# Using the second PSUM bank of each accumulator in the two-layer block, so that paired projections no longer wait for each other's evacuation

A Trainium2 kernel in raw Bass, reviewed for correctness before it was run.

## The reference

~~~python
import math
import jax, jax.numpy as jnp
from jax import lax
import numpy as np
D_MODEL = 1024
BATCH = 1
SEQ = 512
DEPTH = 1
CHUNK = 64
N_META = 16
N_HEADS = 8
HEAD_DIM = 64
V_HEAD_DIM = 2 * HEAD_DIM
ATT_QK = N_HEADS * 2 * HEAD_DIM
ATT_V = N_HEADS * V_HEAD_DIM
CONV_CH = D_MODEL
CONV_K = 31
D_FF = 2816
FFN_CONV_K = 3
QB = 128
NEG_INF = -1e30
IN_COLS = 2 * ATT_QK + ATT_V + 2 * CONV_CH + 2 * D_MODEL
def _rms(x, w, eps=1e-6):
    xf = x.astype(jnp.float32)
    y = xf * lax.rsqrt(jnp.mean(xf * xf, axis=-1, keepdims=True) + eps)
    return (y * w.astype(jnp.float32)).astype(x.dtype)
def _layernorm(x, w, b, eps=1e-5):
    xf = x.astype(jnp.float32)
    mu = jnp.mean(xf, axis=-1, keepdims=True)
    xc = xf - mu
    y = xc * lax.rsqrt(jnp.mean(xc * xc, axis=-1, keepdims=True) + eps)
    return (y * w.astype(jnp.float32) + b.astype(jnp.float32)).astype(x.dtype)
def _causal_dwconv(x, w, b):
    k, c = w.shape
    y = lax.conv_general_dilated(
        x, w[:, None, :].astype(x.dtype), window_strides=(1,), padding=[(k - 1, 0)],
        dimension_numbers=('NWC', 'WIO', 'NWC'), feature_group_count=c)
    return y + b.astype(x.dtype)
def _diff_attention(q, k, v, lam, cid):
    b, lp = q.shape[0], q.shape[1]
    nblk = lp // QB
    qf = q.astype(jnp.float32) * (HEAD_DIM ** -0.5)
    kf = k.astype(jnp.float32)
    vf = v.astype(jnp.float32)
    def block(i):
        start = i * QB
        qb = lax.dynamic_slice_in_dim(qf, start, QB, axis=1)
        qc = lax.dynamic_slice_in_dim(cid, start, QB, axis=0)
        s = jnp.einsum('bqhmd,bkhmd->bhmqk', qb, kf)
        mask = cid[None, :] <= qc[:, None]
        p = jax.nn.softmax(jnp.where(mask, s, NEG_INF), axis=-1)
        a = p[:, :, 0] - lam * p[:, :, 1]
        return jnp.einsum('bhqk,bkhe->bqhe', a, vf)
    o = lax.map(block, jnp.arange(nblk))
    return jnp.moveaxis(o, 0, 1).reshape(b, lp, N_HEADS, V_HEAD_DIM)
def first_inputs(seed: int = 0) -> dict:
    key = jax.random.key(seed)
    ks = jax.random.split(key, 24)
    f32 = jnp.float32
    nrm = lambda k, shape, scale: (jax.random.normal(k, shape, f32) * scale)
    gain = lambda k, shape: 1.0 + 0.05 * jax.random.normal(k, shape, f32)
    L = DEPTH
    return {
        "x": nrm(ks[0], (BATCH, SEQ, D_MODEL), 1.0),
        "meta_tokens": nrm(ks[1], (N_META, D_MODEL), 0.5),
        "norm_mix_w": gain(ks[2], (L, D_MODEL)),
        "w_in": nrm(ks[3], (L, D_MODEL, IN_COLS), D_MODEL ** -0.5),
        "lambda_q1": nrm(ks[4], (L, HEAD_DIM), 0.1),
        "lambda_k1": nrm(ks[5], (L, HEAD_DIM), 0.1),
        "lambda_q2": nrm(ks[6], (L, HEAD_DIM), 0.1),
        "lambda_k2": nrm(ks[7], (L, HEAD_DIM), 0.1),
        "subln_w": gain(ks[8], (L, V_HEAD_DIM)),
        "conv_dw_w": nrm(ks[9], (L, CONV_K, CONV_CH), CONV_K ** -0.5),
        "conv_dw_b": nrm(ks[10], (L, CONV_CH), 0.02),
        "conv_ln_w": gain(ks[11], (L, CONV_CH)),
        "conv_ln_b": nrm(ks[12], (L, CONV_CH), 0.02),
        "w_conv_out": nrm(ks[13], (L, CONV_CH, D_MODEL), CONV_CH ** -0.5),
        "w_out": nrm(ks[14], (L, D_MODEL, D_MODEL), D_MODEL ** -0.5),
        "norm_ffn_w": gain(ks[15], (L, D_MODEL)),
        "w_up": nrm(ks[16], (L, D_MODEL, 2 * D_FF), D_MODEL ** -0.5),
        "ffn_dw_w": nrm(ks[17], (L, FFN_CONV_K, 2 * D_FF), FFN_CONV_K ** -0.5),
        "ffn_dw_b": nrm(ks[18], (L, 2 * D_FF), 0.02),
        "w_down": nrm(ks[19], (L, D_FF, D_MODEL), D_FF ** -0.5),
        "norm_final_w": gain(ks[20], (D_MODEL,)),
    }
def first_block(x, meta_tokens, norm_mix_w, w_in, lambda_q1, lambda_k1, lambda_q2, lambda_k2,
              subln_w, conv_dw_w, conv_dw_b, conv_ln_w, conv_ln_b, w_conv_out, w_out,
              norm_ffn_w, w_up, ffn_dw_w, ffn_dw_b, w_down, norm_final_w):
    b, s, d = x.shape
    total = s + N_META
    lp = ((total + QB - 1) // QB) * QB
    meta = jnp.broadcast_to(meta_tokens[None].astype(x.dtype), (b, N_META, d))
    h = jnp.concatenate([meta, x], axis=1)
    h = jnp.pad(h, ((0, 0), (0, lp - total), (0, 0)))
    pos = jnp.arange(lp)
    cid = jnp.where(pos < N_META, 0, (pos - N_META) // CHUNK + 1)
    splits = [ATT_QK, 2 * ATT_QK, 2 * ATT_QK + ATT_V,
              2 * ATT_QK + ATT_V + 2 * CONV_CH, 2 * ATT_QK + ATT_V + 2 * CONV_CH + D_MODEL]
    for l in range(DEPTH):
        lambda_init = 0.8 - 0.6 * math.exp(-0.3 * l)
        n = _rms(h, norm_mix_w[l])
        z = n @ w_in[l]
        q, k, v, glu, g_att, g_conv = jnp.split(z, splits, axis=-1)
        lam = (jnp.exp(jnp.sum(lambda_q1[l].astype(jnp.float32) * lambda_k1[l].astype(jnp.float32)))
               - jnp.exp(jnp.sum(lambda_q2[l].astype(jnp.float32) * lambda_k2[l].astype(jnp.float32)))
               + lambda_init)
        q = q.reshape(b, lp, N_HEADS, 2, HEAD_DIM)
        k = k.reshape(b, lp, N_HEADS, 2, HEAD_DIM)
        v = v.reshape(b, lp, N_HEADS, V_HEAD_DIM)
        o = _diff_attention(q, k, v, lam, cid)
        y_att = (_rms(o, subln_w[l]) * (1.0 - lambda_init)).reshape(b, lp, ATT_V).astype(h.dtype)
        u = glu[..., :CONV_CH] * jax.nn.sigmoid(glu[..., CONV_CH:])
        u = _causal_dwconv(u, conv_dw_w[l], conv_dw_b[l])
        u = jax.nn.silu(_layernorm(u, conv_ln_w[l], conv_ln_b[l]))
        y_conv = u @ w_conv_out[l]
        m = jax.nn.sigmoid(g_att) * y_att + jax.nn.sigmoid(g_conv) * y_conv
        h = h + m @ w_out[l]
        n2 = _rms(h, norm_ffn_w[l])
        up = _causal_dwconv(n2 @ w_up[l], ffn_dw_w[l], ffn_dw_b[l])
        gate, val = jnp.split(up, 2, axis=-1)
        h = h + (jax.nn.silu(gate) * val) @ w_down[l]
    out = _rms(h, norm_final_w)
    return out[:, N_META:N_META + s]
DEPTH_2 = 2
EXPAND = 2
D_MIX = EXPAND * D_MODEL
D_CONV = D_MIX // 2
D_RET = D_MIX - D_CONV
CONV_GROUPS = 8
CONV_K_2 = 3
RET_HEADS = 8
RET_HEAD_DIM = D_RET // RET_HEADS
CHUNK_2 = 128
ROPE_BASE = 10000.0
NORM_EPS = 1e-6
IN_COLS_2 = 4 * D_CONV + 4 * D_RET
def rms_norm(x, g, eps=NORM_EPS):
    xf = x.astype(jnp.float32)
    y = xf * lax.rsqrt(jnp.mean(xf * xf, axis=-1, keepdims=True) + eps)
    return (y * g.astype(jnp.float32)).astype(x.dtype)
def rotary_tables(positions):
    half = RET_HEAD_DIM // 2
    inv_freq = 1.0 / (ROPE_BASE ** (jnp.arange(half, dtype=jnp.float32) / half))
    ang = positions.astype(jnp.float32)[..., None] * inv_freq
    return jnp.cos(ang)[:, :, None, :], jnp.sin(ang)[:, :, None, :]
def apply_rotary(x, cos, sin):
    xf = x.astype(jnp.float32)
    x1, x2 = jnp.split(xf, 2, axis=-1)
    return jnp.concatenate([x1 * cos - x2 * sin, x2 * cos + x1 * sin], axis=-1).astype(x.dtype)
def causal_depthwise_conv(u, w):
    c = u.shape[-1]
    return lax.conv_general_dilated(
        u, w.astype(u.dtype)[:, None, :], window_strides=(1,), padding=[(CONV_K_2 - 1, 0)],
        dimension_numbers=("NWC", "WIO", "NWC"), feature_group_count=c)
def retention_chunkwise(q, k, v, log_gamma):
    b, s, h, dh = q.shape
    n = s // CHUNK_2
    q = q.reshape(b, n, CHUNK_2, h, dh)
    k = k.reshape(b, n, CHUNK_2, h, dh) * (dh ** -0.5)
    v = v.reshape(b, n, CHUNK_2, h, dh)
    idx = jnp.arange(CHUNK_2, dtype=jnp.float32)
    diff = idx[:, None] - idx[None, :]
    causal = diff >= 0
    decay = jnp.where(causal[None], jnp.exp(log_gamma[:, None, None] * jnp.where(causal, diff, 0.0)[None]), 0.0)
    scores = jnp.einsum("bnihd,bnjhd->bnhij", q, k).astype(jnp.float32) * decay
    intra = jnp.einsum("bnhij,bnjhe->bnihe", scores, v.astype(jnp.float32))
    k_w = jnp.exp((CHUNK_2 - 1 - idx)[:, None] * log_gamma[None, :])
    kv = jnp.einsum("bnjhd,bnjhe->nbhde", k.astype(jnp.float32) * k_w[:, :, None],
                    v.astype(jnp.float32))
    chunk_decay = jnp.exp(CHUNK_2 * log_gamma)[None, :, None, None]
    def step(state, kv_n):
        return chunk_decay * state + kv_n, state
    init = jnp.zeros((b, h, dh, dh), jnp.float32)
    _, prev = lax.scan(step, init, kv)
    q_w = jnp.exp((idx + 1.0)[:, None] * log_gamma[None, :])
    cross = jnp.einsum("bnihd,nbhde->bnihe", q.astype(jnp.float32) * q_w[:, :, None], prev)
    return (intra + cross).reshape(b, s, h, dh)
def second_inputs(seed: int = 0) -> dict:
    key = jax.random.key(seed)
    kx, kp, kn1, kw1, kc, kw2, kn2 = jax.random.split(key, 7)
    x = jax.random.normal(kx, (BATCH, SEQ, D_MODEL), jnp.float32)
    offsets = jax.random.randint(kp, (BATCH, 1), 0, 1024, dtype=jnp.int32)
    positions = offsets + jnp.arange(SEQ, dtype=jnp.int32)[None, :]
    pre_norm = 1.0 + 0.05 * jax.random.normal(kn1, (DEPTH_2, D_MODEL), jnp.float32)
    w_in = jax.random.normal(kw1, (DEPTH_2, D_MODEL, IN_COLS_2), jnp.float32) * D_MODEL ** -0.5
    conv_w = jax.random.normal(kc, (DEPTH_2, CONV_K_2, D_CONV), jnp.float32) * CONV_K_2 ** -0.5
    w_out = jax.random.normal(kw2, (DEPTH_2, D_MIX, D_MODEL), jnp.float32) * D_MIX ** -0.5
    post_norm = 1.0 + 0.05 * jax.random.normal(kn2, (DEPTH_2, D_MODEL), jnp.float32)
    return {"x": x, "positions": positions, "pre_norm": pre_norm, "w_in": w_in,
            "conv_w": conv_w, "w_out": w_out, "post_norm": post_norm}
def second_block(x, positions, pre_norm, w_in, conv_w, w_out, post_norm):
    b, s, _ = x.shape
    cos, sin = rotary_tables(positions)
    log_gamma = jnp.log1p(-jnp.exp2(-5.0 - jnp.arange(RET_HEADS, dtype=jnp.float32)))
    cuts = [D_CONV, 2 * D_CONV, 3 * D_CONV, 4 * D_CONV,
            4 * D_CONV + D_RET, 4 * D_CONV + 2 * D_RET, 4 * D_CONV + 3 * D_RET]
    for layer in range(DEPTH_2):
        h = rms_norm(x, pre_norm[layer])
        proj = jnp.einsum("bsd,dp->bsp", h, w_in[layer])
        c_b, c_c, c_x, c_z, r_q, r_k, r_v, r_z = jnp.split(proj, cuts, axis=-1)
        y_conv = c_b * causal_depthwise_conv(c_c * c_x, conv_w[layer])
        y_conv = y_conv * jax.nn.silu(c_z)
        q = apply_rotary(r_q.reshape(b, s, RET_HEADS, RET_HEAD_DIM), cos, sin)
        k = apply_rotary(r_k.reshape(b, s, RET_HEADS, RET_HEAD_DIM), cos, sin)
        v = r_v.reshape(b, s, RET_HEADS, RET_HEAD_DIM)
        ret = retention_chunkwise(q, k, v, log_gamma)
        ret = ret * lax.rsqrt(jnp.mean(ret * ret, axis=-1, keepdims=True) + NORM_EPS)
        y_ret = ret.reshape(b, s, D_RET).astype(h.dtype) * jax.nn.silu(r_z)
        mix = jnp.concatenate([y_conv.astype(h.dtype), y_ret], axis=-1)
        out = jnp.einsum("bse,ed->bsd", mix, w_out[layer])
        x = x + rms_norm(out, post_norm[layer]).astype(x.dtype)
    return x
def setup_inputs(seed=0):
    out = dict(first_inputs(seed))
    for name, value in second_inputs(seed + 1).items():
        if name != "x":
            out[name + "_2"] = value
    return out
def reference(
    x, meta_tokens, norm_mix_w, w_in, lambda_q1, lambda_k1, lambda_q2, lambda_k2, subln_w,
    conv_dw_w, conv_dw_b, conv_ln_w, conv_ln_b, w_conv_out, w_out, norm_ffn_w, w_up, ffn_dw_w,
    ffn_dw_b, w_down, norm_final_w, positions_2, pre_norm_2, w_in_2, conv_w_2, w_out_2,
    post_norm_2,
):
    x = first_block(
        x, meta_tokens, norm_mix_w, w_in, lambda_q1, lambda_k1, lambda_q2, lambda_k2, subln_w,
        conv_dw_w, conv_dw_b, conv_ln_w, conv_ln_b, w_conv_out, w_out, norm_ffn_w, w_up,
        ffn_dw_w, ffn_dw_b, w_down, norm_final_w,
    )
    return second_block(
        x, positions_2, pre_norm_2, w_in_2, conv_w_2, w_out_2, post_norm_2,
    )
_drawn_inputs = setup_inputs
def setup_inputs(seed=0):
    import zlib
    import numpy as np
    out = dict(_drawn_inputs(seed))
    spreads = {}
    factors = {'conv_ln_b': 3.718}
    for name, (base, spread) in spreads.items():
        noise = np.random.default_rng([zlib.crc32(name.encode()), seed]).standard_normal(out[name].shape)
        drawn = base * np.exp(spread * noise) if base else spread * noise
        out[name] = __import__('jax').numpy.asarray(drawn.astype(out[name].dtype))
    for name, factor in factors.items():
        out[name] = (out[name] * factor).astype(out[name].dtype)
    return out
~~~

## The kernel before

This version passed the check below.

Parts that the change does not touch are left out, as marked.

~~~python
import concourse.bass as bass
from concourse import mybir
from contextlib import ExitStack
P = 128
D = 1024
KT = D // P
SEQ = 512
META = 16
T1 = META + SEQ
ROW = 576
LOW = 256
HIGH = T1 - LOW
CW = 256
NQT = SEQ // P
HD = 64
CHUNK = 64
TAPS = 31
PAD = TAPS - 1
DFF = 2816
FT = DFF // P
FTAPS = 3
FPAD = FTAPS - 1
LAYERS = 2
RH = 8
LAMBDA_INIT = 0.2
NEG = -1e30
TWO_PI = 6.283185307179586
# ... lines 28 to 30 left out
ROUND = 12582912.0
PI_MAX = 3.1415925
B_GLU, B_ATT, B_CO, B_WO, B_FF, B_LAY = 0, 4, 14, 16, 18, 35
LAY_B = 20
LAY_F = 36
FF_B = 6
C_DW, C_FW = 0, 256
C_FB = C_FW + 132
C_SUB = C_FB + 44
C_V = 512
V_CB, V_LW, V_LB, V_MIX, V_FFN, V_PRE, V_ADD = [C_V + 8 * n for n in range(6)] + [C_V + 56]
C_C2 = C_V + 80
ST_MIX, ST_HEADS, ST_LN, ST_FFN, ST_LAY = 0, 1, 5, 6, 7
LAY_ST = 6
LAY_BC = 2
ST_END = ST_LAY + LAYERS * LAY_ST
BC_END = ST_LAY + LAYERS * LAY_BC
KINDS = [None, 0, 1, 2, 3]
UNITS = 10
SM_STEPS = 2 * (2 + 3 * 3 + 7)
G_TAPS = 10
A_TAPS = TAPS - G_TAPS
def build(nc, io, out):
    fp32, f32r, i32 = mybir.dt.float32, mybir.dt.float32r, mybir.dt.int32
    ALU, ACT, AX = mybir.AluOpType, mybir.ActivationFunctionType, mybir.AxisListType
# ... lines 56 to 64 left out
    with ctx:
        def sb(name, shape, dt=fp32, at=None):
            return (at or ctx).enter_context(nc.sbuf_tensor(name, shape, dt))
        def sem(name):
            return ctx.enter_context(nc.semaphore(name))
# ... lines 70 to 146 left out
        acc = [ctx.enter_context(nc.psum_tensor(f"acc{j}", [P, 2, 512], fp32)) for j in range(2)]
        sc = ctx.enter_context(nc.psum_tensor("sc", [P, 2, 512], fp32))
        tr = ctx.enter_context(nc.psum_tensor("tr", [P, 2, 512], fp32))
# ... lines 150 to 237 left out
        def _(pool):
# ... lines 239 to 271 left out
            power(ST_FFN, 5)
            pool.memset(z[:, :, 0:FPAD], 0.0).then_inc(s["pads_done"], 1)
            for half in range(2):
                for jj in range(2):
                    pool.wait_ge(evac[jj], 2 * B_LAY - 1 + 2 * half)
                pool.memset(h[:, half * 4:half * 4 + 4, META:], 0.0).then_inc(s["h_zero"], 1)
            with pool.Fori(0, LAYERS) as l:
                power(l * LAY_ST + ST_LAY, 4)
                power(l * LAY_ST + ST_LAY + 1, 4)
                pool.wait_ge(s["st_pow"], l * LAY_ST + ST_LAY + 2)
                for hh in range(2):
                    pool.tensor_tensor(pp2[:, 4 * hh:4 * hh + 4], pw[:, 0:4], pw[:, 0:4], ALU.mult).then_inc(s["pp"], 1)
                    pool.tensor_copy(pp[:, 4 * hh:4 * hh + 4], pw[:, 0:4]).then_inc(s["pp"], 1)
                with pool.Fori(0, 4) as i:
                    pool.wait_ge(s["st_var"], l * LAY_ST + i + ST_LAY + 3)
                    pool.tensor_tensor(pw[:, 0:8], var[:, 0:8], minus_half[:, 0:8], ALU.pow).then_inc(s["pwh"], 1)
                    pool.wait_ge(s["pwh"], l * 4 + i + 1)
                    pool.wait_ge(s["pp"], l * 4 + 4)
                    pool.tensor_tensor(pw[:, 0:8], pw[:, 0:8], pp[:, :], ALU.mult).then_inc(s["st_pow"], 1)
            power(ST_END, 4)
        @block.tensor
        def _(pe):
            def tile(j, jj, f, b, x_hi_, x_lo_, width, kt=KT, k0=0, start=True, stop=True,
                     ready=None, part=None):
                ks = range(kt) if part is None else part
                if ks[0] == 0:
                    if jj == 0:
                        pe.wait_ge(lo_full[j], b + 1)
                    if start:
                        pe.wait_ge(evac[jj], f + 1)
                pieces = [(0, 0, width, 0)] if width <= 512 else [(0, 0, LOW, 512 - LOW), (1, LOW, HIGH, 0)]
                for k in ks:
                    if ready is not None:
                        pe.wait_ge(s[ready[0]], ready[1] + k + 1)
                    passes = ((w_hi, x_lo_), (w_hi, x_hi_), (w_lo, x_hi_))
                    for p, (w, x) in enumerate(passes):
                        for bank, c, n, at_ in pieces:
                            last = pe.matmul(acc[jj][:, bank, at_:at_ + n], w[j][:, k, jj * P:(jj + 1) * P],
                                             x[:, k0 + k, c:c + n],
                                             start=start and k == 0 and p == 0,
                                             stop=stop and k == kt - 1 and p == 2)
                return last
            def steps_in_turn(kt):
                return [(jj, [k]) for k in range(5) for jj in range(2)] + [(0, range(5, kt)), (1, range(5, kt))]
            def steps_last_late(kt):
                return [(jj, ks) for ks in (range(kt - 2), range(kt - 2, kt)) for jj in range(2)]
            def chunk(j, b, f, x_hi_, x_lo_, width, kt=KT, ready=None, steps=None):
                for jj, ks in steps(kt) if steps else ((0, range(kt)), (1, range(kt))):
                    last = tile(j, jj, f, b, x_hi_, x_lo_, width, kt, ready=None if jj else ready, part=ks)
                    if ks[-1] == kt - 1:
                        last.then_inc(acc_full[jj], 1)
            def token_sums(r, srcs, last_col):
                blocks = [q * P for q in range(NQT)] + ([last_col] if last_col else [])
# ... lines 325 to 376 left out
            with pe.Fori(0, 4) as i:
                b1 = i * 2 + B_ATT + 1
                f1 = i * 4 + 2 * B_ATT + 2
                def v_block(q):
# ... lines 381 to 391 left out
                    if q >= NQT - 1:
                        last.then_inc(acc_full[jj], 1)
                done = [0]
                def fill(n):
                    for x in range(done[0], done[0] + n):
                        c, jj, k = x // (2 * KT), x // KT % 2, x % KT
                        last = tile((1, 0, 1)[c], jj, f1 + 1 + c, b1 + (c + 1) // 2, n_hi, n_lo, T1, part=[k])
                        if k == KT - 1:
                            last.then_inc(acc_full[jj], 1)
                    done[0] += n
                unit0 = i * UNITS
                def scores(uu):
# ... lines 404 to 426 left out
                    last.then_inc(s["s_full"], 1)
                def turn(uu):
                    kind = KINDS[uu % 5]
                    a = e[:, uu % 2, 0]
# ... lines 431 to 486 left out
            def g_conv(a, b):
                for x in range(a, b):
                    j, jj, k = x // (2 * KT), x // KT % 2, x % KT
                    last = tile(j, jj, 2 * B_CO - 2 + j, B_CO - 1, n_hi, n_lo, T1, part=[k])
                    if k == KT - 1:
                        last.then_inc(acc_full[jj], 1)
            pe.wait_ge(s["rb_full"], ST_HEADS + 4)
            pe.wait_ge(s["mean_all"], KT + 1)
# ... lines 495 to 522 left out
            def feed_forward(b0, f0, g0, n, kt):
                with pe.Fori(0, n) as i:
                    for j in range(2):
                        chunk(j, i + b0, i * 2 + f0 + j, n_hi, n_lo, T1, ready=("n_full", KT) if j == 0 else None,
                              steps=None if j else steps_in_turn)
                with pe.Fori(0, 2) as i:
                    for j in range(2):
                        chunk(j, i + (b0 + n), i * 2 + (f0 + 2 * n) + j, m_hi, m_lo, SEQ, kt,
                              ready=("gl_full", g0) if j == 0 else None, steps=None if j else steps_last_late)
            with pe.Fori(0, 2) as g:
                feed_forward(g * FF_B + B_FF, g * (2 * FF_B) + 2 * B_FF, g * KT, 4, KT)
            pe.wait_ge(s["pos_f"], 1)
            pe.matmul(sc[:, 0, 0:SEQ], ones[0:1, 0:1].to_broadcast([1, P]), sin[0:1, :], start=True,
                      stop=True).then_inc(s["pos_full"], 1)
            feed_forward(B_FF + 2 * FF_B, 2 * (B_FF + 2 * FF_B), 2 * KT, 3, FT - 2 * KT)
            pe.wait_ge(s["pos_done"], 1)
            with pe.Fori(0, LAYERS) as l:
                b_l = l * LAY_B + B_LAY
                f_l = l * LAY_F + 2 * B_LAY
                st_l = l * LAY_ST + ST_LAY
                bc_l = l * LAY_BC + ST_LAY
                pe.wait_ge(s["ss_full"], l * (2 * KT) + 3 * KT)
                token_sums(None, [ssum], 0)
                broadcast(st_l, [tr], 0)
                tile(0, 0, f_l, b_l, s_hi, s_lo, SEQ, ready=("n_full", l * KT + 2 * KT)).then_inc(acc_full[0], 1)
                tile(0, 1, f_l, b_l, s_hi, s_lo, SEQ, part=range(0, 6))
                pe.wait_ge(s["ss_full"], l * (2 * KT) + 4 * KT)
                token_sums(None, [ssum], 0)
                tile(0, 1, f_l, b_l, s_hi, s_lo, SEQ, part=range(6, KT)).then_inc(acc_full[1], 1)
                tile(1, 0, f_l + 1, b_l, s_hi, s_lo, SEQ).then_inc(acc_full[0], 1)
                broadcast(st_l + 1, [tr], 0)
                tile(1, 1, f_l + 1, b_l, s_hi, s_lo, SEQ).then_inc(acc_full[1], 1)
                with pe.Fori(0, 4) as i:
                    b1, f1 = b_l + i * 2, f_l + i * 4
                    hd0 = l * 8 + i * 2
                    pe.wait_ge(lo_full[0], b1 + 2)
                    for q in range(NQT):
                        jj = q // 2
                        if q % 2 == 0:
                            pe.wait_ge(evac[jj], f1 + 3)
                        for k in range(KT):
                            for p, (x, w) in enumerate(((s_lo, w_hi), (s_hi, w_hi), (s_hi, w_lo))):
                                last = pe.matmul(acc[jj][:, 0, (q % 2) * CW:(q % 2 + 1) * CW],
                                                 x[:, k, q * P:(q + 1) * P], w[0][:, k, :],
                                                 start=k == 0 and p == 0, stop=k == KT - 1 and p == 2)
                        if q % 2:
                            last.then_inc(acc_full[jj], 1)
                    def z_steps(a, b):
                        for x in range(a, b):
                            last = tile(1, x // KT, f1 + 3, b1 + 1, s_hi, s_lo, SEQ, part=[x % KT])
                            if x % KT == KT - 1:
                                last.then_inc(acc_full[x // KT], 1)
                    def scores_t(hh):
                        if hh == 0:
# ... lines 577 to 586 left out
                    def retain(hh):
                        dst = ret_at(hh)
                        pe.wait_ge(s["st_full"], hd0 + hh + 1)
                        if hh == 0:
                            pe.wait_ge(evac[0], f1 + 4)
                            pe.wait_ge(evac[1], f1 + 4)
                        for q in range(NQT):
                            for kb in range(q + 1):
                                c = st_at(kb) + (q - kb) * P
                                last = pe.matmul(dst[:, q * P:(q + 1) * P], st[:, c:c + P],
                                                 rv[:, kb, hh * P:(hh + 1) * P], start=kb == 0, stop=kb == q)
                        last.then_inc(s["ro_psum"], 1)
                    def turn(hh):
                        pe.wait_ge(s["retm"], hd0 + hh + 1)
                        for q in range(NQT):
                            last = pe.transpose(sc[:, hh, q * P:(q + 1) * P], rq[:, hh, q * P:(q + 1) * P], ident[:, :])
                        last.then_inc(s["turned"], 1)
                    scores_t(0)
                    z_steps(0, 4)
                    scores_t(1)
                    retain(0)
                    z_steps(4, 8)
                    retain(1)
                    z_steps(8, 16)
                    for jj in range(2):
                        tile(0, jj, f1 + 4, b1 + 2, s_hi, s_lo, SEQ).then_inc(acc_full[jj], 1)
                        turn(jj)
                    chunk(1, b1 + 2, f1 + 5, s_hi, s_lo, SEQ)
                with pe.Fori(0, 3) as i:
                    b1, f1 = b_l + i * 2 + 9, f_l + i * 4 + 18
                    for n in range(4):
                        chunk(n % 2, b1 + n // 2, f1 + n, s_hi, s_lo, SEQ)
                for n in range(2):
                    chunk(n, b_l + 15, f_l + 30 + n, s_hi, s_lo, SEQ)
                with pe.Fori(0, 4) as i:
                    b1, f1 = b_l + i + 16, f_l + i + 32
                    for jj, ks in steps_last_late(KT):
                        last = tile(0, jj, f1, b1, x_hi, x_lo, SEQ, stop=False,
                                    ready=("c_done", l * 8) if jj == 0 else None, part=ks)
                    last.then_inc(s["wo_half"], 1)
                    for jj in range(2):
                        tile(1, jj, f1, b1, x_hi, x_lo, SEQ, k0=8, start=False,
                             ready=("ret_done", l * 8) if jj == 0 else None).then_inc(acc_full[jj], 1)
            pe.wait_ge(s["ss_full"], (2 * LAYERS + 3) * KT)
            token_sums(None, [ssum], 0)
            pe.wait_ge(s["obw"], KT)
            pe.wait_ge(s["st_var"], ST_END + 1)
            for q in range(NQT):
                if q >= 2:
                    pe.wait_ge(s["o_cp"], q - 1)
                for dst, src, c in ((tr if q % 2 else acc[0], ob, 0), (sc if q % 2 else acc[1], h, META)):
                    for t in range(KT):
                        last = pe.transpose(dst[:, t // 4, (t % 4) * P:(t % 4 + 1) * P],
                                            src[:, t, c + q * P:c + (q + 1) * P], ident[:, :])
                last.then_inc(s["o_tr"], 1)
# ... lines 642 to 646 left out
        def _(act):
            def hi(j, b, wait):
                act.wait_ge(raw_full[j], b * 16 + 16)
                if wait is not None:
                    act.wait_ge(wait[0], wait[1])
                act.activation(w_hi[j][:, :, :], raw[j][:, :, :], ACT.Copy).then_inc(hi_full[j], 1)
            def hi_for(j, b, f):
                hi(j, b, (acc_full[1], f - 1))
            def copy_tile(jj, f, dst, func=ACT.Copy, scale=1.0, src=None):
                act.wait_ge(acc_full[jj], f + 1)
                act.activation(dst, pair(acc[jj]) if src is None else src, func, scale=scale).then_inc(evac[jj], 1)
            def square(n, t, src, wait, j=None, width=T1, first=False):
                act.wait_ge(wait[0], wait[1])
                if not first:
                    act.wait_ge(s["ss_full"], n + t - 1)
                act.activation(sq[:, t % 2 if j is None else j, 0:width], src, ACT.Square).then_inc(s["sq_full"], 1)
            def rstd(r, srcs, meta):
                act.wait_ge(s["st_bc"], r + 1)
# ... lines 665 to 668 left out
                last.then_inc(s["rb_full"], 1)
            def round_n(idx, width):
                for t in range(KT):
                    act.wait_ge(s["nf_full"], idx + (t + 1))
                    act.activation(n_hi[:, t, 0:width], nf[:, t % 2, 0:width], ACT.Copy).then_inc(s["nh_full"], 1)
            for n, name in enumerate(("lambda_q1", "lambda_k1", "lambda_q2", "lambda_k2")):
                act.dma_start(lam4[:, n * HD:(n + 1) * HD], io[name]).then_inc(s["ld_small"], 16)
            for q in range(NQT + 1):
                c, n = (META + q * P, P) if q < NQT else (0, META)
# ... lines 678 to 797 left out
            with act.Fori(0, 2) as i:
                for j in range(2):
                    f = i * 2 + 2 * B_CO + j
                    hi_for(1 - j, i + B_CO + j, f + 1)
                    for jj in range(2):
                        t = i * 4 + 2 * j + jj
                        act.wait_ge(s["m_full"], t + 1)
                        act.activation(one(m_hi[:, ds(t, 1), 0:T1]), nf[:, jj, :], ACT.Copy).then_inc(s["mh_full"], 1)
            def squares_of_h(i, b, f, n, nxt=True, src=h, width=T1):
                for j in range(2):
                    if j == 0 or nxt:
                        hi_for(1 - j, b + j, f + j + 1)
                    for jj in range(2):
                        t = i * 4 + 2 * j + jj
                        act.wait_ge(evac[jj], f + j + 2)
                        act.wait_ge(s["ss_full"], t + (n - 1))
                        act.activation(sq[:, jj, 0:width], one(src[:, ds(t, 1), :]), ACT.Square).then_inc(s["sq_full"], 1)
            with act.Fori(0, 2) as i:
                squares_of_h(i, i + B_WO, i * 2 + 2 * B_WO, KT)
            rstd(ST_FFN, [tr], 1)
            act.dma_start(cos[0:1, :].bitcast(i32), io["positions_2"]).then_inc(s["ld_pos"], 16)
            round_n(KT, T1)
            def up(b0, f0, g0, n):
                with act.Fori(0, n) as i:
# ... lines 822 to 836 left out
                    for jj in range(2):
                        act.wait_ge(s["g_full"], tl + jj + 1)
                        act.activation(one(m_hi[:, ds(i * 2 + jj, 1), 0:SEQ]), nf[:, jj, 0:SEQ], ACT.Copy).then_inc(s["gh_full"], 1)
            with act.Fori(0, 2) as g:
                b_g = g * FF_B + B_FF
# ... lines 842 to 849 left out
            act.wait_ge(s["trig_s"], 1)
            act.activation(cos[:, :], cos[:, :], ACT.Sin).then_inc(s["trig_done"], 1)
            act.activation(sin[:, :], sin[:, :], ACT.Sin, scale=freq[:, 1:2]).then_inc(s["trig_done"], 1)
            with act.Fori(0, LAYERS) as l:
                b_l = l * LAY_B + B_LAY
# ... lines 855 to 867 left out
                with act.Fori(0, 4) as i:
# ... lines 869 to 885 left out
                    for jj in range(2):
                        act.wait_ge(evac[jj], f1 + 5)
                        act.activation(rk[:, jj, :], rk[:, jj, :], ACT.Silu).then_inc(s["z_silu"], 1)
                    hi_for(1, b1 + 2, f1 + 5)
                    for hh in range(2):
# ... lines 891 to 911 left out
                def project(i, nxt=True):
# ... lines 913 to 915 left out
                    for jj in range(2):
                        act.wait_ge(acc_full[jj], f1 + 1)
                        act.wait_ge(s["ss_full"], l * (2 * KT) + i * 2 + (4 * KT + jj - 1))
                        act.activation(one(ob[:, ds(i * 2 + jj, 1), :]), acc[jj][:, 0, :], ACT.Copy)
                        act.activation(sq[:, jj, 0:SEQ], acc[jj][:, 0, :], ACT.Square).then_inc(evac[jj], 1)
                    if nxt:
                        hi(1, b1 + 1, (acc_full[1], f1 + 1))
# ... lines 923 to 933 left out
        def _(dve):
# ... lines 935 to 938 left out
            def start_sum(n):
                dve.memset(ssum[:, :], 0.0).then_inc(s["ss_zero"], 1)
            def add_square(n, t, wait, j, width=T1):
                dve.wait_ge(wait[0], wait[1])
                dve.wait_ge(s["ss_zero"], ss_now[0])
# ... lines 944 to 948 left out
            def mean_square(r, cols, scale, eps):
                dve.wait_ge(s["st_sum"], r + 1)
                dve.tensor_scalar(var[:, 0:cols], sc[:, 0, 0:cols], scale, eps, ALU.mult,
                                  ALU.add).then_inc(s["st_var"], 1)
            def normalise(r, idx, weight, c0, width):
                dve.wait_ge(s["rb_full"], r + 1)
                def rest(t):
                    dve.wait_ge(s["nh_full"], idx + (t + 1))
                    dve.tensor_tensor(n_lo[:, t, 0:width], nf[:, t % 2, 0:width],
                                      n_hi[:, t, 0:width].bitcast(fp32), ALU.subtract).then_inc(s["n_full"], 1)
                for t in range(KT):
                    if t >= 2:
# ... lines 961 to 994 left out
            normalise(ST_MIX, 0, lambda t: column(V_MIX + t), 0, T1)
            def tap(t, k, before, first=False):
                src = one(u[:, ds(t, 1), k:k + T1])
                dst = one(y[:, ds(t, 1), :])
                w = par[:, ds(t + (C_DW + 8 * k), 1)]
                if before is not None:
                    dve.wait_ge(s["conv"], before)
                if first:
                    dve.tensor_scalar(dst, src, w, par[:, ds(t + V_CB, 1)], ALU.mult, ALU.add).then_inc(s["conv"], 1)
                else:
                    dve.scalar_tensor_tensor(out=dst, in0=src, scalar=w, in1=dst, op0=ALU.mult,
# ... lines 1006 to 1022 left out
            def glu(i, taps):
# ... lines 1024 to 1032 left out
                for jj in range(2):
                    dve.wait_ge(acc_full[jj], f + 2)
                    dve.tensor_tensor(one(u[:, ds(i * 2 + jj, 1), PAD:]), pair(acc[jj]), sq[:, jj, :],
                                      ALU.mult).then_inc(evac[jj], 1)
# ... lines 1037 to 1138 left out
            for t in range(KT):
                if t >= 2:
                    dve.wait_ge(s["su_full"], t - 1)
                dve.tensor_tensor(nf[:, t % 2, :], y[:, t, :], rb[:, 0, :], ALU.mult).then_inc(s["t_full"], 1)
                if t:
                    rest_u(t - 1)
# ... lines 1145 to 1147 left out
            with dve.Fori(0, 2) as i:
                for j in range(2):
                    f = i * 2 + 2 * B_CO + j
                    lo(1 - j, i + B_CO + j)
                    for jj in range(2):
                        t = i * 4 + 2 * j + jj
                        dve.wait_ge(acc_full[jj], f + 1)
                        dve.scalar_tensor_tensor(out=nf[:, jj, :], in0=one(ga[:, ds(t, 1), :]), scalar=1.0,
                                                 in1=pair(acc[jj]), op0=ALU.add, op1=ALU.mult).then_inc(evac[jj], 1)
                        dve.wait_ge(evac[jj], f + 2)
                        dve.scalar_tensor_tensor(out=nf[:, jj, :], in0=nf[:, jj, :], scalar=0.5,
# ... lines 1159 to 1164 left out
            def add_to_h(i, b, f, n=None, nxt=True, c0=0):
                for j in range(2):
                    if j == 0 or nxt:
                        lo(1 - j, b + j)
                    for jj in range(2):
                        h_t = one(h[:, ds(i * 4 + 2 * j + jj, 1), c0:])
                        dve.wait_ge(acc_full[jj], f + j + 1)
                        dve.tensor_tensor(h_t, acc[jj][:, 0, :] if c0 else pair(acc[jj]), h_t, ALU.add).then_inc(evac[jj], 1)
                    if n is not None:
                        for jj in range(2):
# ... lines 1175 to 1183 left out
            def up(b0, g0, n):
                with dve.Fori(0, n) as i:
# ... lines 1186 to 1198 left out
                    for jj in range(2):
                        dve.wait_ge(s["ffs_full"], tl + jj + 1)
                        dve.wait_ge(s["ff"], tl * 4 + 7 + jj)
                        dve.tensor_tensor(nf[:, jj, 0:SEQ], zy[:, jj, META:], zy[:, 2 + jj, META:], ALU.mult).then_inc(s["g_full"], 1)
                    for jj in range(2):
                        dve.wait_ge(s["gh_full"], tl + jj + 1)
# ... lines 1205 to 1214 left out
            dve.wait_ge(s["ld_pos"], 16)
            dve.tensor_copy(sin[0:1, :], cos[0:1, :].bitcast(i32)).then_inc(s["pos_f"], 1)
            dve.wait_ge(s["pos_full"], 1)
            ang, kk = decay[:, 0, :], decay[:, 1, :]
# ... lines 1219 to 1239 left out
            for i in range(2):
                for j in range(2):
# ... lines 1242 to 1244 left out
                    for jj in range(2):
                        t = i * 4 + 2 * j + jj
                        dve.wait_ge(acc_full[jj], f + j + 1)
                        dve.tensor_tensor(ob[:, t, :], acc[jj][:, 0, :], h[:, t, META:], ALU.add).then_inc(evac[jj], 1)
                    for jj in range(2):
                        t = i * 4 + 2 * j + jj
                        add_square(2 * KT, t, (s["sq_full"], t + 2 * KT + 1), jj, width=SEQ)
            dve.wait_ge(s["trig_done"], 2)
            with dve.Fori(0, LAYERS) as l:
# ... lines 1254 to 1263 left out
                for t in range(KT + 2):
                    if t < KT:
                        if t >= 2:
                            dve.wait_ge(s["h_full"], l * KT + (t - 1))
                        dve.scalar_tensor_tensor(out=nf[:, t % 2, 0:SEQ], in0=ob[:, t, :],
                                                 scalar=par[:, ds(l * 8 + (V_ADD + t), 1)], in1=rb[:, 0, 0:SEQ],
                                                 op0=ALU.mult, op1=ALU.mult).then_inc(s["post"], 1)
                    if 1 <= t <= KT:
                        dve.wait_ge(s["post"], l * KT + t)
                        dve.tensor_tensor(h[:, t - 1, META:], h[:, t - 1, META:], nf[:, (t - 1) % 2, 0:SEQ],
                                          ALU.add).then_inc(s["h_full"], 1)
                    if t >= 2:
                        dve.wait_ge(s["nh_full"], l * KT + (2 * KT + t - 1))
                        dve.scalar_tensor_tensor(out=s_lo[:, t - 2, :], in0=h[:, t - 2, META:],
                                                 scalar=par[:, ds(l * 8 + (V_PRE + t - 2), 1)],
                                                 in1=s_hi[:, t - 2, :].bitcast(fp32), op0=ALU.mult,
                                                 op1=ALU.subtract).then_inc(s["n_full"], 1)
                for t in range(KT):
                    dve.wait_ge(s["sq_full"], l * KT + (3 * KT + t + 1))
                    dve.wait_ge(s["ss_zero"], l * 2 + 4)
                    dve.wait_ge(s["ss_full"], ss_l + t)
                    dve.tensor_tensor(ssum[:, 0:SEQ], ssum[:, 0:SEQ], sq[:, t % 2, 0:SEQ], ALU.add).then_inc(s["ss_full"], 1)
                mean_square(bc_l + 1, 4, 1.0 / D, 1e-6)
                lo(1, b_l)
                with dve.Fori(0, 4) as i:
                    b1, f1 = b_l + i * 2, f_l + i * 4
                    hd0 = l * 8 + i * 2
                    def rotate(jj, f, dst, before):
                        x, t2 = acc[jj], nf[:, jj, 0:SEQ]
                        if before is not None:
                            dve.wait_ge(s["qk_full"], before)
                        dve.wait_ge(acc_full[jj], f + 1)
                        dve.tensor_tensor(t2[HD:P], x[0:HD, 0, :], sin[0:HD, :], ALU.mult)
                        dve.tensor_tensor(t2[0:HD], x[HD:P, 0, :], sin[HD:P, :], ALU.mult)
                        dve.tensor_tensor(dst[:, jj, :], x[:, 0, :], cos[:, :], ALU.mult).then_inc(evac[jj], 1)
                        dve.wait_ge(evac[jj], f + 2)
                        dve.tensor_tensor(dst[:, jj, :], dst[:, jj, :], t2, ALU.add).then_inc(s["qk_full"], 1)
                    def decays(hh):
                        dve.wait_ge(s["st_psum"], hd0 + hh + 1)
                        if hh == 0:
                            dve.wait_ge(s["ld_decay"], l * 64 + i * 16 + 16)
                        else:
                            dve.wait_ge(s["ro_psum"], hd0 + 1)
                        c = 0
                        for kb in range(NQT):
                            w = SEQ - kb * P
                            src = scores_at(kb)
                            last = dve.scalar_tensor_tensor(out=st[:, c:c + w], in0=src, scalar=pp2[:, kb:kb + 1],
                                                            in1=decay[:, hh, 0:w], op0=ALU.mult, op1=ALU.mult)
                            c += w
                        last.then_inc(s["st_full"], 1)
                    for jj in range(2):
                        rotate(jj, f1, rq, None)
                    lo(0, b1 + 1)
                    for jj in range(2):
                        rotate(jj, f1 + 1, rk, l * 16 + i * 4 + jj + 1)
                    lo(1, b1 + 1)
                    def scale_z(jj):
                        dve.wait_ge(acc_full[jj], f1 + 4)
                        dve.tensor_tensor(rk[:, jj, :], acc[jj][:, 0, :], rp[:, :], ALU.mult).then_inc(evac[jj], 1)
                    dve.wait_ge(s["pp"], l * 4 + 4)
                    decays(0)
                    decays(1)
                    lo(0, b1 + 2)
                    dve.wait_ge(s["rb_full"], bc_l + 2)
                    scale_z(0)
                    dve.wait_ge(s["ret"], hd0 + 2)
                    dve.tensor_tensor(head_ms[:, :], es[:, :, :].rearrange("p a n -> p (a n)"), pp2[:, :],
                                      ALU.mult).then_inc(s["hv"], 1)
                    dve.wait_ge(s["hv"], l * 4 + i + 1)
                    dve.tensor_scalar(var[:, 0:8], head_ms[:, :], 1.0 / P, 1e-6, ALU.mult, ALU.add).then_inc(s["st_var"], 1)
                    scale_z(1)
                    dve.wait_ge(s["st_pow"], st_l + i + 3)
                    for hh in range(2):
                        dve.tensor_tensor(rq[:, hh, :].rearrange("p (q n) -> p q n", n=P),
                                          ret_at(hh).rearrange("p (q n) -> p q n", n=P),
                                          pw[:, 4 * hh:4 * hh + 4].rearrange("p (q o) -> p q o", o=1).to_broadcast([P, NQT, P]),
                                          ALU.mult).then_inc(s["retm"], 1)
                    lo(1, b1 + 2)
                    for jj in range(2):
                        dve.wait_ge(s["z_silu"], hd0 + jj + 1)
                        dve.wait_ge(s["turned"], hd0 + jj + 1)
                        dve.tensor_tensor(nf[:, jj, 0:SEQ], sc[:, jj, :], rk[:, jj, :], ALU.mult).then_inc(s["ret_full"], 1)
                    for jj in range(2):
                        x_t = ds(i * 2 + 8 + jj, 1)
                        dve.wait_ge(s["reth_full"], hd0 + jj + 1)
                        dve.tensor_tensor(one(x_lo[:, x_t, :]), nf[:, jj, 0:SEQ], one(x_hi[:, x_t, :]).bitcast(fp32),
                                          ALU.subtract).then_inc(s["ret_done"], 1)
                    dve.wait_ge(s["ret_done"], hd0 + 2)
                start_sum(0)
                dve.memset(cp[:, :, 0:FPAD], 0.0).then_inc(s["cpad"], 1)
                dve.tensor_tensor(rb[:, 0, 0:SEQ], rp[:, :], rp[:, :], ALU.mult).then_inc(s["rp2"], 1)
                with dve.Fori(0, 4) as i:
                    b1, f1 = b_l + i * 2 + 8, f_l + i * 4 + 16
                    tc = l * 8 + i * 2
                    dve.wait_ge(s["rp2"], l + 1)
                    for jj in range(2):
                        dve.wait_ge(acc_full[jj], f1 + 1)
                        dve.tensor_tensor(cc[:, jj, :], acc[jj][:, 0, :], rb[:, 0, 0:SEQ], ALU.mult).then_inc(evac[jj], 1)
                    lo(0, b1 + 1)
                    for jj in range(2):
                        dve.wait_ge(evac[jj], f1 + 2)
                        dve.wait_ge(acc_full[jj], f1 + 2)
                        dve.tensor_tensor(cp[:, jj, FPAD:], acc[jj][:, 0, :], cc[:, jj, :], ALU.mult).then_inc(evac[jj], 1)
                    for k in (1, 0):
                        for jj in range(2):
                            if k == 1:
                                dve.wait_ge(s["cy0_full"], tc + jj + 1)
                            else:
                                dve.wait_ge(s["cconv"], tc * 2 + jj + 1)
                            dve.scalar_tensor_tensor(out=cy[:, jj, :], in0=cp[:, jj, k:k + SEQ],
                                                     scalar=par[:, ds(l * 24 + i * 2 + (C_C2 + 8 * k + jj), 1)],
                                                     in1=cy[:, jj, :], op0=ALU.mult, op1=ALU.add).then_inc(s["cconv"], 1)
                    lo(1, b1 + 1)
                    for jj in range(2):
                        dve.wait_ge(acc_full[jj], f1 + 3)
                        dve.wait_ge(s["cconv"], tc * 2 + 3 + jj)
                        dve.tensor_tensor(cy[:, jj, :], acc[jj][:, 0, :], cy[:, jj, :], ALU.mult).then_inc(evac[jj], 1)
                    for jj in range(2):
                        dve.wait_ge(evac[jj], f1 + 4)
                        dve.tensor_tensor(cy[:, jj, :], cy[:, jj, :], rp[:, :], ALU.mult).then_inc(s["cbr"], 1)
                    lo(0, b1 + 2)
                    for jj in range(2):
                        dve.wait_ge(acc_full[jj], f1 + 4)
                        dve.tensor_tensor(cz[:, jj, :], acc[jj][:, 0, :], rp[:, :], ALU.mult).then_inc(evac[jj], 1)
                    for jj in range(2):
                        dve.wait_ge(s["cz_silu"], tc + jj + 1)
                        dve.tensor_tensor(nf[:, jj, 0:SEQ], cy[:, jj, :], cz[:, jj, :], ALU.mult).then_inc(s["cm_full"], 1)
                    lo(1, b1 + 2)
                    for jj in range(2):
# ... lines 1394 to 1419 left out
            for q in range(NQT):
                dve.wait_ge(s["o_sc"], q + 1)
                rows_q = outs[:, q % 2, :].rearrange("p (a n) -> p a n", a=2)
                dve.tensor_tensor(rows_q, rows_q, (sc if q % 2 else acc[1])[:, :, :], ALU.add).then_inc(s["o_cp"], 1)
NAMES = ["x", "meta_tokens", "norm_mix_w", "w_in", "lambda_q1", "lambda_k1", "lambda_q2", "lambda_k2", "subln_w",
         "conv_dw_w", "conv_dw_b", "conv_ln_w", "conv_ln_b", "w_conv_out", "w_out", "norm_ffn_w", "w_up", "ffn_dw_w",
         "ffn_dw_b", "w_down", "norm_final_w", "positions_2", "pre_norm_2", "w_in_2", "conv_w_2", "w_out_2",
         "post_norm_2"]
def constants():
# ... lines 1429 to 1431 left out
    freq = np.stack([np.tile(inv, 2), np.repeat(np.float32([1.0, -1.0]), half)], axis=1)
# ... lines 1433 to 1436 left out
def kernel(**inputs):
# ... lines 1438 to 1443 left out
    for name, value in given.items():
        a = np.ascontiguousarray(value)
        arrays[f"in_{name}"] = a
        io[name] = nc.dram_tensor(f"in_{name}", a.shape, mybir.dt.from_np(a.dtype), kind="ExternalInput").ap()
    out = nc.dram_tensor("out_0", (1, SEQ, D), mybir.dt.float32, kind="ExternalOutput").ap()
# ... lines 1449 to 1452 left out
~~~

## The change

In the retention block a projection is 512 columns wide and fills only bank 0 of `acc[jj]`, so every fill waits until the previous one has been read out. The change places the key projection and the `c_x` projection in bank 1. TensorE can then compute them while VectorE still reads the query or `c_c` result in bank 0. `tile` gains a `bank` argument that skips the evacuation wait, the two readers (`rotate` and the `cp` product) read bank 1, and both head transposes are issued before the second half of the next query projection.

~~~diff
--- before.py
+++ after.py
@@ -291,16 +291,16 @@
             power(ST_END, 4)
         @block.tensor
         def _(pe):
             def tile(j, jj, f, b, x_hi_, x_lo_, width, kt=KT, k0=0, start=True, stop=True,
-                     ready=None, part=None):
+                     ready=None, part=None, bank=0):
                 ks = range(kt) if part is None else part
                 if ks[0] == 0:
                     if jj == 0:
                         pe.wait_ge(lo_full[j], b + 1)
-                    if start:
+                    if start and not bank:
                         pe.wait_ge(evac[jj], f + 1)
-                pieces = [(0, 0, width, 0)] if width <= 512 else [(0, 0, LOW, 512 - LOW), (1, LOW, HIGH, 0)]
+                pieces = [(bank, 0, width, 0)] if width <= 512 else [(0, 0, LOW, 512 - LOW), (1, LOW, HIGH, 0)]
                 for k in ks:
                     if ready is not None:
                         pe.wait_ge(s[ready[0]], ready[1] + k + 1)
                     passes = ((w_hi, x_lo_), (w_hi, x_hi_), (w_lo, x_hi_))
@@ -548,11 +548,11 @@
                 tile(0, 1, f_l, b_l, s_hi, s_lo, SEQ, part=range(0, 6))
                 pe.wait_ge(s["ss_full"], l * (2 * KT) + 4 * KT)
                 token_sums(None, [ssum], 0)
                 tile(0, 1, f_l, b_l, s_hi, s_lo, SEQ, part=range(6, KT)).then_inc(acc_full[1], 1)
-                tile(1, 0, f_l + 1, b_l, s_hi, s_lo, SEQ).then_inc(acc_full[0], 1)
+                tile(1, 0, f_l + 1, b_l, s_hi, s_lo, SEQ, bank=1).then_inc(acc_full[0], 1)
                 broadcast(st_l + 1, [tr], 0)
-                tile(1, 1, f_l + 1, b_l, s_hi, s_lo, SEQ).then_inc(acc_full[1], 1)
+                tile(1, 1, f_l + 1, b_l, s_hi, s_lo, SEQ, bank=1).then_inc(acc_full[1], 1)
                 with pe.Fori(0, 4) as i:
                     b1, f1 = b_l + i * 2, f_l + i * 4
                     hd0 = l * 8 + i * 2
                     pe.wait_ge(lo_full[0], b1 + 2)
@@ -609,14 +609,19 @@
                     retain(1)
                     z_steps(8, 16)
                     for jj in range(2):
                         tile(0, jj, f1 + 4, b1 + 2, s_hi, s_lo, SEQ).then_inc(acc_full[jj], 1)
-                        turn(jj)
-                    chunk(1, b1 + 2, f1 + 5, s_hi, s_lo, SEQ)
+                        if jj == 0:
+                            turn(0)
+                            turn(1)
+                    for jj in range(2):
+                        tile(1, jj, f1 + 5, b1 + 2, s_hi, s_lo, SEQ, bank=1).then_inc(acc_full[jj], 1)
                 with pe.Fori(0, 3) as i:
                     b1, f1 = b_l + i * 2 + 9, f_l + i * 4 + 18
-                    for n in range(4):
+                    for n in range(3):
                         chunk(n % 2, b1 + n // 2, f1 + n, s_hi, s_lo, SEQ)
+                    for jj in range(2):
+                        tile(1, jj, f1 + 3, b1 + 1, s_hi, s_lo, SEQ, bank=1).then_inc(acc_full[jj], 1)
                 for n in range(2):
                     chunk(n, b_l + 15, f_l + 30 + n, s_hi, s_lo, SEQ)
                 with pe.Fori(0, 4) as i:
                     b1, f1 = b_l + i + 16, f_l + i + 32
@@ -1287,16 +1292,16 @@
                 lo(1, b_l)
                 with dve.Fori(0, 4) as i:
                     b1, f1 = b_l + i * 2, f_l + i * 4
                     hd0 = l * 8 + i * 2
-                    def rotate(jj, f, dst, before):
-                        x, t2 = acc[jj], nf[:, jj, 0:SEQ]
+                    def rotate(jj, f, dst, before, bank):
+                        x, t2 = acc[jj][:, bank, :], nf[:, jj, 0:SEQ]
                         if before is not None:
                             dve.wait_ge(s["qk_full"], before)
                         dve.wait_ge(acc_full[jj], f + 1)
-                        dve.tensor_tensor(t2[HD:P], x[0:HD, 0, :], sin[0:HD, :], ALU.mult)
-                        dve.tensor_tensor(t2[0:HD], x[HD:P, 0, :], sin[HD:P, :], ALU.mult)
-                        dve.tensor_tensor(dst[:, jj, :], x[:, 0, :], cos[:, :], ALU.mult).then_inc(evac[jj], 1)
+                        dve.tensor_tensor(t2[HD:P], x[0:HD], sin[0:HD, :], ALU.mult)
+                        dve.tensor_tensor(t2[0:HD], x[HD:P], sin[HD:P, :], ALU.mult)
+                        dve.tensor_tensor(dst[:, jj, :], x[:, :], cos[:, :], ALU.mult).then_inc(evac[jj], 1)
                         dve.wait_ge(evac[jj], f + 2)
                         dve.tensor_tensor(dst[:, jj, :], dst[:, jj, :], t2, ALU.add).then_inc(s["qk_full"], 1)
                     def decays(hh):
                         dve.wait_ge(s["st_psum"], hd0 + hh + 1)
@@ -1312,12 +1317,12 @@
                                                             in1=decay[:, hh, 0:w], op0=ALU.mult, op1=ALU.mult)
                             c += w
                         last.then_inc(s["st_full"], 1)
                     for jj in range(2):
-                        rotate(jj, f1, rq, None)
+                        rotate(jj, f1, rq, None, 0)
                     lo(0, b1 + 1)
                     for jj in range(2):
-                        rotate(jj, f1 + 1, rk, l * 16 + i * 4 + jj + 1)
+                        rotate(jj, f1 + 1, rk, l * 16 + i * 4 + jj + 1, 1)
                     lo(1, b1 + 1)
                     def scale_z(jj):
                         dve.wait_ge(acc_full[jj], f1 + 4)
                         dve.tensor_tensor(rk[:, jj, :], acc[jj][:, 0, :], rp[:, :], ALU.mult).then_inc(evac[jj], 1)
@@ -1363,9 +1368,9 @@
                     lo(0, b1 + 1)
                     for jj in range(2):
                         dve.wait_ge(evac[jj], f1 + 2)
                         dve.wait_ge(acc_full[jj], f1 + 2)
-                        dve.tensor_tensor(cp[:, jj, FPAD:], acc[jj][:, 0, :], cc[:, jj, :], ALU.mult).then_inc(evac[jj], 1)
+                        dve.tensor_tensor(cp[:, jj, FPAD:], acc[jj][:, 1, :], cc[:, jj, :], ALU.mult).then_inc(evac[jj], 1)
                     for k in (1, 0):
                         for jj in range(2):
                             if k == 1:
                                 dve.wait_ge(s["cy0_full"], tc + jj + 1)
~~~

## The check

The check is the build for the chip, then a run in the instruction-level simulator with its race detector on. The run must end, and the outputs must be finite and agree with the reference within bounds. The ways it can end:

A. it passes
B. a data race: two accesses to the same memory (SBUF, PSUM or DRAM) that nothing orders, a PSUM bank conflict among them
C. a semaphore race: a wait that different increments can meet, or an increment or clear that is not ordered with a wait and can change what the wait sees
D. deadlock or hang: instructions wait on each other for ever, whether the build finds the cycle, the simulator stops, or the run times out
E. NaN or inf turns up in an output or on the way
F. wrong values: finite, but they differ from the reference by more than the check allows
G. a read of memory that was never written or still holds another tile's data, or an access out of bounds
H. the build refuses the kernel: no space, an operand or instruction that the hardware rules do not allow, or a check of the builder such as low-precision accumulation
I. the chip stops the program with an error

## The review, before the run

**Dropped wait, the main risk.** `if start and not bank: pe.wait_ge(evac[jj], f + 1)` means a bank-1 fill no longer waits for fill f-1. `evac` reaches f+2 once fill f is read out. A bank-1 fill f therefore needs only the last user of bank 1 to be finished, and needs fill f-1 to be in bank 0.
- Fill f-1 was issued just before, for the same `jj`, and waited for `evac >= f`, so fills up to f-2 are read out.
- The next fill f+1 goes to bank 0 and waits for `evac >= f+2`, which covers both outstanding fills.
- Both fills of a pair are read out by VectorE in program order (q then k, `cc` then `cp`), so the two increments cannot swap.

**Fill numbers against readers.**
- Before the head loop: q is f_l in bank 0, k is f_l+1 in bank 1.
- Head trip i: f1+4 goes to bank 0 and f1+5 to bank 1. At i=3 these are f_l+16 and f_l+17, which VectorE's conv trip 0 reads as `cc` (bank 0) and `cp` (bank 1).
- Conv trip i on TensorE has f1 = f_l+4i+18, and f1+3 = f_l+21, 25, 29 goes to bank 1. VectorE's `cp` reads f_l+17, 21, 25, 29. These match.
- v, z, `c_b`, `c_z` and the output projection stay in bank 0 on both sides.

**Other users of bank 1.** `scores_at` and `ret_at` are not shown. Scores need 1280 columns (three banks) and the results need two, so without reuse five banks are wanted and `sc` plus `tr` give four. Some of this may sit in bank 1 of `acc`. This place deserves the least trust.
- Before scores: the v block waits for `evac[jj] >= f1 + 3` on both accumulators, so k has left bank 1.
- After: the f1+5 fill follows `turn(1)`, which waits for `retm >= hd0+2`. VectorE gives that only after its `ret` wait (ScalarE's statistics, apparently from `ret_at`), both `decays`, and its own reads of `ret_at`.
- Any placement in bank 1 is therefore closed at both ends.

**Hoisted `turn(1)`.** `retm` needs `scale_z(1)`, `ret` and `st_pow`. None of them needs the second half of fill f1+4, so there is no cycle. The evacuation wait that used to precede it, `evac[1] >= f1+5`, comes from `scale_z(1)`, which is earlier than `retm` in VectorE's program. `sc[:, 1]` is free for the same reason.

**Layer start.** `broadcast(st_l + 1, [tr], 0)` no longer sits behind the q evacuation. The first read of `tr` is still ordered: tile f_l waits for `n_full`, which VectorE issues after using `rb`. For layer 0, bank 1's earlier 528-column fills were drained through the `evac` chain of the bank-0 fills that follow them.

**Weights.** `hi_for` waits on `acc_full[1]`, and `jj == 1` still comes last in every fill. `tile(1, 0, ...)` still waits for `lo_full[1]`. `w_hi` and `w_lo` are not overwritten early.

**Semaphores.** Each replaced `chunk` still gives one `acc_full` increment per `jj`. ScalarE's `evac` increments (apparently v, and the output projection) remain separated from VectorE's by TensorE waits.

**PSUM rules.** The Trainium skill's page "PSUM — Partial Sum Buffer" makes collisions and the `first_mm` clear a matter of bank and quadrant. Writing bank 1 while VectorE reads bank 0 is allowed, and `start` in bank 1 leaves bank 0 alone. Each fill covers all 512 columns, so nothing unwritten is read.

**Python details.** The loop `for bank, c, n, at_ in pieces` shadows the parameter, but only after `pieces` and the wait test have used it. `x = acc[jj][:, bank, :]` is sliced as `x[0:HD]`, a form already used for `t2`. Shapes remain [64, 512] and [128, 512]. Arithmetic and summation order do not change.

**SBUF reuse.** `rq` and `nf` are protected by `turned`, `reth_full` and `qk_full`, all unchanged.

Chances: A 0.89, B 0.05, C 0.01, D 0.02, E 0.005, F 0.015, G 0.005, H 0.005, I 0.

Forecast: A

## The result

The version passed the check. It also gave the right result on a Trainium2 chip.

## An earlier try

An earlier version of this change failed with a semaphore race:

~~~text
SemaphoreRace: Activation (I-5498) increments semaphore 108:evac0 from 73 to 74 and is not ordered after DVE (I-8298)'s wait for it >= 73, which can be met by DVE (I-8294) (incremented it to 73) and also by this update: on hardware the wait may pass after either.
~~~

From that version to this one:

~~~diff
--- before.py
+++ after.py
@@ -553,19 +553,19 @@
                 broadcast(st_l + 1, [tr], 0)
                 tile(1, 1, f_l + 1, b_l, s_hi, s_lo, SEQ, bank=1).then_inc(acc_full[1], 1)
                 with pe.Fori(0, 4) as i:
                     b1, f1 = b_l + i * 2, f_l + i * 4
                     hd0 = l * 8 + i * 2
                     pe.wait_ge(lo_full[0], b1 + 2)
                     for q in range(NQT):
                         jj = q // 2
                         if q % 2 == 0:
-                            pe.wait_ge(evac[jj], f1 + 2)
+                            pe.wait_ge(evac[jj], f1 + 3)
                         for k in range(KT):
                             for p, (x, w) in enumerate(((s_lo, w_hi), (s_hi, w_hi), (s_hi, w_lo))):
                                 last = pe.matmul(acc[jj][:, 0, (q % 2) * CW:(q % 2 + 1) * CW],
                                                  x[:, k, q * P:(q + 1) * P], w[0][:, k, :],
                                                  start=k == 0 and p == 0, stop=k == KT - 1 and p == 2)
                         if q % 2:
                             last.then_inc(acc_full[jj], 1)
                     def z_steps(a, b):
                         for x in range(a, b):
~~~

## Which parts matter

Each of these was run through the same check:

- the change without its part at lines 552 to 619 (from `tile(1, 0, f_l + 1, b_l, s_hi, s_lo, SEQ).then_inc(acc_full[0], 1)`) of the kernel before: read memory that it had not written, or went out of bounds ("RuntimeError: Attempt to read data for psum tensor acc1 (id: 2) accessed memory that's partially uninitialized")
- the change without its part at lines 1296 to 1298 (from `dve.tensor_tensor(t2[HD:P], x[0:HD, 0, :], sin[0:HD, :], ALU.mult)`) of the kernel before: was refused by the build ("IndexError: too many indices for AP: access pattern is 2-dimensional, but 3 were indexed /   line 1454, in kernel: build(nc, io, out) /   line 938, in build: @block.vector")

## Why

**Numbering.** The printed `evac` waits agree with one rule: fill f of `acc[jj]` takes `evac[jj]` to f+2. In `rotate` the third product increments `evac[jj]`, then `dve.wait_ge(evac[jj], f + 2)` guards the add.

**The dropped wait.** `if start and not bank` lets a bank-1 fill start without `evac >= f+1`.
- The fill before it on the same `jj` sits in bank 0 and waited for `evac >= f`, so everything up to fill f-2 has been read.
- Only fill f-1 can still be in flight, and it is in the other bank.
- For the first such fill, f = 71 (layer 0, `f_l = 2 * B_LAY = 70`), fill 70 waited for `evac >= 71`. The earlier 528-column fills, which also used bank 1, were drained by then.

**Where the overlap must end.** Two outstanding fills are safe for the counter because VectorE evacuates both, in program order: q then k, and `cc` then `cp`. The v fill, f1+2, whose increment comes from ScalarE, must not be outstanding together with k. It is held by `pe.wait_ge(evac[jj], f1 + 3)`, a line this change leaves alone.

The earlier try had f1 + 2 there, and its report can be counted out. At l = 0, i = 0, f1 = 70.
- VectorE's wait for `evac0 >= 73` is the one in `rotate` for k, since f + 2 = 71 + 2.
- The proper increment to 73 is that call's third product.
- The Activation increment from 73 to 74 has the count of v's evacuation, since 72 + 2 = 74.

In bank terms the weaker wait looks enough, because q has left bank 0 when `evac` is 72. But v could then be filled and copied by ScalarE while k was still being read. ScalarE's increment could make 73, and VectorE's add could start on an unfinished `dst`. With f1 + 3, TensorE starts v only after VectorE's own 73, so ScalarE's increment always comes later.

**Same rule elsewhere.**
- The f1+4 fill waits for `evac >= f1 + 5`, so z has been read. The f1+5 fill goes to bank 1, and the next trip's v waits for f1 + 7.
- In the convolution, TensorE puts f_l+17 (the last head trip) and f_l+21, 25, 29 in bank 1. VectorE reads `acc[jj][:, 1, :]` for exactly those four.
- The following bank-0 `c_b` fill waits until both members of the pair are read.

**Writers and readers must move together.**
- Without the TensorE part, the run stopped on partially uninitialized data in `acc1`. This fits the older fills, which wrote only `HIGH` = 272 of the 512 columns of bank 1. The message does not name the reader. Nor does it show why `acc0` was not reported first.
- Without the `rotate` body part, the build failed only because `x` had become two-dimensional. That says nothing about ordering.

**Hoisted `turn(1)`.** It waits for `retm >= hd0+2`. In VectorE's order `scale_z(0)`, `scale_z(1)` and both `retm` products need z, the retention results and the layer's second broadcast from TensorE, all issued earlier; they also wait for `ret` and `st_pow`. None of the printed waits needs the second half of fill f1+4, and the run ended, so there is no cycle.

**Not settled.** `scores_at` and `ret_at` are left out, so it is not visible whether they use bank 1. The printed waits named in the review bound such a use on both sides as far as the shown code goes, and the pass covers the rest. Leaving `cp` on bank 0, keeping the old place of `turn(1)`, and keeping the wait for bank-1 fills were not run.

## On a chip

The version gave the right result on a Trainium2 chip. The Trainium skill's page "PSUM — Partial Sum Buffer" supports the overlap: two engines on different banks ran clean, while the same bank and quadrant raises an error. A simulator pass alone leaves the chip's timing open, and the chip result covers only the timings that occurred; nothing shown tells how many runs were made.

## The review in hindsight

The forecast was right. The deciding step was "Both fills of a pair are read out by VectorE in program order (q then k, `cc` then `cp`), so the two increments cannot swap", joined to the count that at most two fills are outstanding.

One part was thin. The review used `evac[jj] >= f1 + 3` before the v block only to show that "k has left bank 1". The earlier try shows the line has a second duty: it keeps ScalarE's increment for v out of the count that VectorE waits for in `rotate`. The review covered that duty with "remain separated from VectorE's by TensorE waits", without naming a line or a number. Counting 72, 73 and 74 for the first head trip would have shown that f1 + 3 is the smallest safe value.

It also gave the least trust to hidden users of bank 1. The only race shown was in the semaphore instead.

## What to carry to other kernels

When a wait is relaxed because data now sits in another PSUM bank, check the counter as well as the memory. If two engines increment one semaphore, list the increments in order for one trip and into the next, and show that no later one can meet an earlier wait; in the earlier try the bank looked free and the count was not. Find the fill at which the evacuating engine changes and keep the full wait there. Move every reader of the bank with its writer, since here moving only the readers stopped the run on partially uninitialized PSUM.
